# A change to a kernel

A Trainium2 kernel in raw Bass. Each change is traced through the code before it is run; then its result is given, and at the end why.

## The inputs

From the reference program:

~~~python
D_MODEL = 1024
BATCH = 1
SEQ = 512
DEPTH = 2
CHUNK = 64
N_MEM = 256
SB_HEADS = 8
SB_HEAD_DIM = 64
SB_WIDTH = SB_HEADS * SB_HEAD_DIM
SB_BLOCK = 128
CV_WIDTH = D_MODEL // 2
CV_KERNEL = 31
SC_WIDTH = D_MODEL // 2
SC_KERNEL = 3
N_BRANCH = 3
OFF_SB = 0
OFF_CV = OFF_SB + 3 * SB_WIDTH
OFF_SC = OFF_CV + 2 * CV_WIDTH
OFF_GATE = OFF_SC + 3 * SC_WIDTH
IN_WIDTH = OFF_GATE + N_BRANCH * D_MODEL
XA_HEADS = 4
XA_HEAD_DIM = D_MODEL // XA_HEADS
PEER_HEADS = 8
N_KEYS = 128
N_EXPERTS = N_KEYS * N_KEYS
PEER_KEY_DIM = 128
PEER_TOPK = 16
PEER_BLOCK = 128
kernel_name = "hybrid_sb_conformer_shortconv_peer_block"
_drawn_inputs = setup_inputs
def setup_inputs(seed: int = 0) -> dict:
    key = jax.random.key(seed)
    ks = jax.random.split(key, 24)
    f32 = jnp.float32
    nrm = lambda k, shape, s: jax.random.normal(k, shape, f32) * s
    gain = lambda k, shape: 1.0 + 0.01 * jax.random.normal(k, shape, f32)
    L, D = DEPTH, D_MODEL
    return {
        "x": jax.random.normal(ks[0], (BATCH, SEQ, D), f32),
        "mem": jax.random.normal(ks[1], (BATCH, N_MEM, D), f32),
        "norm_mix_g": gain(ks[2], (L, D)),
        "w_in": nrm(ks[3], (L, D, IN_WIDTH), D ** -0.5),
        "conv_dw_w": nrm(ks[4], (L, CV_KERNEL, CV_WIDTH), CV_KERNEL ** -0.5),
        "conv_dw_b": nrm(ks[5], (L, CV_WIDTH), 0.01),
        "conv_ln_g": gain(ks[6], (L, CV_WIDTH)),
        "conv_ln_b": nrm(ks[7], (L, CV_WIDTH), 0.01),
        "sc_w": nrm(ks[8], (L, SC_KERNEL, SC_WIDTH), SC_KERNEL ** -0.5),
        "w_branch": nrm(ks[9], (L, N_BRANCH, SB_WIDTH, D), SB_WIDTH ** -0.5),
        "b_gate": nrm(ks[10], (L, N_BRANCH * D), 0.01),
        "w_out": nrm(ks[11], (L, D, D), D ** -0.5),
        "norm_xa_g": gain(ks[12], (L, D)),
        "norm_mem_g": gain(ks[13], (L, D)),
        "xa_wq": nrm(ks[14], (L, D, D), D ** -0.5),
        "xa_wkv": nrm(ks[15], (L, D, 2 * D), D ** -0.5),
        "xa_wo": nrm(ks[16], (L, D, D), D ** -0.5),
        "norm_ffn_g": gain(ks[17], (L, D)),
        "peer_wq": nrm(ks[18], (L, D, PEER_HEADS * 2 * PEER_KEY_DIM), D ** -0.5),
        "peer_keys": nrm(ks[19], (L, PEER_HEADS, 2, N_KEYS, PEER_KEY_DIM), PEER_KEY_DIM ** -0.5),
        "peer_u": nrm(ks[20], (L, N_EXPERTS, D), D ** -0.5),
        "peer_v": nrm(ks[21], (L, N_EXPERTS, D), PEER_HEADS ** -0.5),
        "final_g": gain(ks[22], (D,)),
    }
def setup_inputs(seed=0):
    import zlib
    import numpy as np
    out = dict(_drawn_inputs(seed))
    spreads = {}
    factors = {'conv_ln_g': 3.082,
     'conv_ln_b': 3.306,
     'b_gate': 3.616,
     'norm_xa_g': 5.547,
     'norm_mem_g': 4.755,
     'final_g': 31.926,
     'norm_ffn_g': 3.615}
    for name, (base, spread) in spreads.items():
        noise = np.random.default_rng([zlib.crc32(name.encode()), seed]).standard_normal(out[name].shape)
        drawn = base * np.exp(spread * noise) if base else spread * noise
        out[name] = __import__('jax').numpy.asarray(drawn.astype(out[name].dtype))
    for name, factor in factors.items():
        out[name] = (out[name] * factor).astype(out[name].dtype)
    return out
~~~

## The kernel

This version passes the check below. Parts that the changes do not touch are left out, as marked.

~~~python
from contextlib import ExitStack
import concourse.bass as bass
from concourse import mybir
P = 128
T = 512
D = 1024
KC = D // P
LAYERS = 2
TB = T // P
N_MEM = 256
MB = N_MEM // P
SB_TILES = 4
# ... lines 13 to 17 left out
PH = 8
LISTS = 2 * PH
NK = 128
TOPK = 16
SEL = PH * TOPK
NEG = -3.0e38
# ... lines 24 to 29 left out
GT = P
DT = T - GT
DB = DT // P
FRONT = 12 + 8 + 12
BACK = 8 + 16 + 8 + 8 + 16
GATES = 3 * KC
PAIRS = NK // 2
FIRST = FRONT // 4 + KC + BACK // 4
GROUPS = P // 16
HALVES = 2 * GROUPS
LEAD = 10
# ... lines 41 to 47 stand in the diff
SELS = (SEL - SEL_EARLY) // (PAIRS // STEPS)
assert SEL_EARLY % GB == 0 and SELS % GB == 0
USES = FIRST + 4 * PAIRS // 4
G1 = FRONT // 4 + KC
ROUNDED = [KC - 1 + 8 + USES - FIRST] * 3 + [8 + USES - FIRST]
STREAM = 4 * PAIRS
HROWS = 16
ROUNDS = 2 * KC
F32 = mybir.dt.float32
F32R = mybir.dt.float32r
# ... lines 58 to 61 left out
AX = mybir.AxisListType
ZW = [T - P * sb for sb in range(TB)]
ZO = [0, 512, 1024, 896]
ZCOLS = sum(ZW)
CONSTS = ("ident", "ones", "negones", "tri", "iota", "negmask", "iota16")
def build_trunk(nc, xT, memT, par_d, const_d, front_d, gates_d, branch_d, back_d, keys_d, expert_d, up_rows, down_rows, outT):
    gate_d = nc.dram_tensor("gate_table", (DB * GROUPS, P, NK, 16), F32, kind="Internal").ap()
    early_d = nc.dram_tensor("early_gelu", (2 * EARLY, P, DT), F32, kind="Internal").ap()
    ctx = ExitStack()
    with ctx:
        def sem(name):
            return ctx.enter_context(nc.semaphore(name))
        top = [(nc.sbuf_base + 63) // 64 * 64]
        def region(size):
            at = top[0]
            top[0] += (size + 31) // 32 * 32
            return at
        def place(name, at, shape, dt):
            return nc.alloc_sbuf_tensor_at(name, [P] + list(shape), dt, offset=at)
# ... lines 81 to 84 left out
        WHI, WLO = region(RING * 4), region(RING * 4)
        whi = place("whi", WHI, [RING], F32R)
        wlo = place("wlo", WLO, [RING], F32R)
        TAIL = 4 * 1024 * 4
        early = (place("early0", RAW + TAIL, [DT], F32), place("early1", WHI + TAIL, [DT], F32))
        selT = place("selT", WLO + TAIL, [3, P], F32)
        h = place("h", region(KC * T * 4), [KC, T], F32)
        XHI, XLO = region(KC * T * 4), region(KC * T * 4)
        xhi = place("xhi", XHI, [KC, T], F32R)
        xlo = place("xlo", XLO, [KC, T], F32R)
        xtok = place("xtok", XHI, [KC, T], F32)[:, :, 0:GT]
        acc = place("acc", XLO, [KC, T], F32)[:, :, 0:GT]
        E = region(24 * T * 4)
        bhi = place("bhi", E, [12, T], F32R)
        blo = place("blo", E + 12 * T * 4, [12, T], F32R)
        sp = place("sp", E + 4 * T * 4, [ZCOLS], F32)
        soft = place("soft", E + 16 * T * 4, [ZCOLS], F32)
        mhi = place("mhi", E + 8192, [KC, N_MEM], F32R)
        mlo = place("mlo", E + 16384, [KC, N_MEM], F32R)
        xvT = place("xvT", E + 24576, [KC, N_MEM], F32)
        xkT = place("xkT", E + 32768, [KC, N_MEM], F32)
        xv = place("xv", E + 40960, [MB, D], F32)
        ohi = place("ohi", E, [KC, T], F32R)
        olo = place("olo", E + 16384, [KC, T], F32R)
# ... lines 109 to 113 left out
        vtok = place("vtok", F + 24576, [TB, T], F32)
# ... lines 115 to 117 left out
        mghi = place("mghi", F, [KC, T], F32R)
        mglo = place("mglo", F + 16384, [KC, T], F32R)
        xqT = place("xqT", F, [KC, T], F32)
        prob = place("prob", F + 16384, [2, TB * N_MEM], F32)
        probT = place("probT", F + 24576, [MB, T], F32)
        gbuf = place("gbuf", E, [2, NK, 16], F32)
        cand = place("cand", E + 16384, [PH, TOPK * TOPK], F32)
        onehot2 = place("onehot2", E + 24576, [HROWS, NK], F32)
        gtile = place("gtile", E, [2, DB * GROUPS, QUAD, 16], F32)
        act_e = place("act_e", E + 24576, [2, 2, DT], F32)
# ... lines 128 to 139 stand in the diff
        vals = place("vals", E + 65536 + 8192, [TB, LISTS, TOPK], F32)
        inds = place("inds", E + 65536 + 12288, [TB, LISTS, TOPK], U32)
        eh = place("eh", E + 65536 + 4096, [2, 2, DT], F32R)
        el = place("el", E + 65536 + 4096 + 2 * 2 * DT * 4, [2, 2, DT], F32R)
        const = place("const", region(6 * 512 + 64), [6 * P + TOPK], F32)
        identb = place("identb", region(256), [P], BF16)
        negmaskb = place("negmaskb", region(256), [P], BF16)
        par = place("par", region(PAR_COLS * 4), [PAR_COLS], F32)
        std = place("std", region(T * 4), [T], F32)
        SQ = region(4 * T * 4)
        sq = place("sq", SQ, [2, T], F32)
        xf = place("xf", SQ + 2 * T * 4, [2, T], F32)
        sg = place("sg", SQ, [3, T], F32)
        pqT = place("pqT", SQ, [2, T], F32)
        rest = place("rest", SQ + 2 * T * 4, [TB, NK], F32)
        UP = region(SB_TILES * (T + 30) * 4 + (T + 2) * 4)
# ... lines 156 to 162 stand in the diff
        ps = ctx.enter_context(nc.psum_tensor("ps", [P, 8, T], F32))
        def acc_bank(tb, half):
            return 2 + 2 * tb + half
        def dot_col(e):
            return small[:, 8 + e % GB:9 + e % GB]
        def gelu_col(e):
            return small[:, 12 + e % GB:13 + e % GB]
        def coef_col(e):
            return small[:, 16 + e % GB:17 + e % GB]
        base_col = small[:, 60:61]
        OUT_BANK = (0, 1, 2, 4, 6, 3, 5, 0)
        def cst(name, w=P):
            k = CONSTS.index(name) * P
            return const[:, k:k + w]
# ... lines 177 to 179 left out
        loaded = [sem(f"loaded{s}") for s in range(4)]
        rounded = [sem(f"rounded{s}") for s in range(4)]
        split = [sem(f"split{s}") for s in range(4)]
        used = [sem(f"used{s}") for s in range(4)]
        x_loaded, par_loaded, const_loaded, mem_loaded, keys_loaded = (
            sem(n) for n in ("x_loaded", "par_loaded", "const_loaded", "mem_loaded", "keys_loaded"))
        consts_ready = sem("consts_ready")
        sq_ready, sq_used, std_ready, xf_ready, xhi_ready, xlo_ready = (
            sem(n) for n in ("sq_ready", "sq_used", "std_ready", "xf_ready", "xhi_ready", "xlo_ready"))
        h_ready = sem("h_ready")
        qkv_copied, vt_done, vt_copied = sem("qkv_copied"), sem("vt_done"), sem("vt_copied")
        z_done, ln_ready, sp_ready, c_done, a_ready, y_done = (
            sem(n) for n in ("z_done", "ln_ready", "sp_ready", "c_done", "a_ready", "y_done"))
        yhi_ready, ylo_ready = sem("yhi_ready"), sem("ylo_ready")
        cv_sig, cv_u, conv_ready = sem("cv_sig"), sem("cv_u"), sem("conv_ready")
        mu_done, dev_ready, dsq_ready, var_done, ln_std, ln_scaled, chi_ready, clo_ready = (
            sem(n) for n in ("mu_done", "dev_ready", "dsq_ready", "var_done", "ln_std", "ln_scaled", "chi_ready", "clo_ready"))
        sc_copied, sc_cx, sc_y, shi_ready, slo_ready = (
            sem(n) for n in ("sc_copied", "sc_cx", "sc_y", "shi_ready", "slo_ready"))
        gate_sig, br_done, br_used, mlo_ready = (sem(n) for n in ("gate_sig", "br_done", "br_used", "mlo_ready"))
        kv_copied, xvt_done, xvt_copied, xq_copied = (sem(n) for n in ("kv_copied", "xvt_done", "xvt_copied", "xq_copied"))
        xs_done, xs_neg, xs_exp, xs_norm, xt_done, xt_copied, xo_done, xohi_ready, xolo_ready = (
            sem(n) for n in ("xs_done", "xs_neg", "xs_exp", "xs_norm", "xt_done", "xt_copied", "xo_done", "xohi_ready", "xolo_ready"))
# ... lines 203 to 208 stand in the diff
        early_stored = [sem(f"early_stored{s}") for s in range(2)]
        w_ready, eh_ready, el_ready = (sem(n) for n in ("w_ready", "eh_ready", "el_ready"))
        gt_loaded = [sem(f"gt_loaded{k}") for k in range(2)]
        act_loaded = [sem(f"act_loaded{k}") for k in range(2)]
        xt_turned, xtok_hi, gidx_ready = sem("xt_turned"), sem("xtok_hi"), sem("gidx_ready")
        u_loaded = [sem(f"u_loaded{k}") for k in range(GB)]
        v_loaded = [sem(f"v_loaded{k}") for k in range(GB)]
        dot_done, coef_ready, axpy_done = sem("dot_done"), sem("coef_ready"), sem("axpy_done")
        down_done, acc_out, acc_out2, acc_turned, h_final = (sem(n) for n in ("down_done", "acc_out", "acc_out2", "acc_turned", "h_final"))
        out_ready, out_stored = sem("out_ready"), sem("out_stored")
# ... lines 219 to 222 left out
        def _(sp_):
# ... lines 224 to 226 left out
            def feed(s, L, use, row, src, width=1024):
                at = eng.snap(row)
                n = eng.snap(L * USES + use)
                eng.wait_ge(split[s], n)
                eng.dma_start(raw[:, SLOT[s]:SLOT[s] + width], src[at]).then_inc(loaded[s], 16)
            with eng.Fori(0, LAYERS) as L:
# ... lines 233 to 243 left out
                XB = (BACK - LISTS) // 4
# ... lines 245 to 285 left out
        def _(pool):
# ... lines 287 to 295 left out
            def low(s, L, count):
                a, b = SLOT[s], SLOT[s] + 1024
                pool.wait_ge(rounded[s], L * ROUNDED[s] + count)
                eng.tensor_tensor(wlo[:, a:b], raw[:, a:b], whi[:, a:b].bitcast(F32), ALU.subtract).then_inc(split[s], 1)
# ... lines 300 to 337 left out
        def _(act):
            A = nc.scalar.activation
# ... lines 340 to 357 left out
            def load_gates(j, q):
                at = act.snap(j * (2 * STEPS) + QUAD * q)
                act.dma_start(gtile[:, q % 2, :, :, :], gate_d[:, :, bass.ds(at, QUAD), :].rearrange("h p a t -> p h a t")).then_inc(gt_loaded[q % 2], 16)
            def load_acts(j, r):
                at = act.snap(j * (2 * STEPS) + 2 * r)
# ... lines 363 to 365 left out
            with act.Fori(0, LAYERS) as L:
# ... lines 367 to 447 left out
                def xs_exps(hd):
                    act.wait_ge(xs_neg, L * XA_HEADS + hd + 1)
                    for tb in range(TB):
                        a = 8 + 4 * (hd % 2) + tb
                        A(prob[:, hd % 2, tb * N_MEM:(tb + 1) * N_MEM],
                          ps[:, tb // 2, (tb % 2) * N_MEM:(tb % 2 + 1) * N_MEM],
                          ACT.Exp, bias=small[:, a:a + 1], accum_out=small[:, a + 8:a + 9]).then_inc(xs_exp, 1)
                def xt_copies(hd):
                    act.wait_ge(xo_done, L * (XA_HEADS * 2) + hd * 2)
                    for m in range(MB):
                        act.wait_ge(xt_done, L * (XA_HEADS * MB) + hd * MB + m + 1)
                        A(probT[:, m, :], ps[:, 4 + m, :], ACT.Copy).then_inc(xt_copied, 1)
                def xo_copies(hd):
                    for c in range(2):
                        act.wait_ge(xo_done, L * (XA_HEADS * 2) + hd * 2 + c + 1)
                        A(ohi[:, 2 * hd + c, :], ps[:, 6 + c, :], ACT.Copy).then_inc(xohi_ready, 1)
# ... lines 464 to 481 left out
                xo_copies(2)
                xt_copies(3)
                xo_copies(3)
                act.wait_ge(h_ready, (L + 1) * ROUNDS)
                norm(L, 3, lambda c: h[:, c, :], T, xhi)
                for l in range(LISTS):
                    panel(l % 4, L, base + 8 + l // 4)
                    if l >= 2:
                        act.wait_ge(score_done, L * LISTS + l - 1)
                    A(pqT[:, l % 2, :], ps[:, l % 4, :], ACT.Copy).then_inc(pq_copied, 1)
                    round_panel(l % 4, L, base + 8 + l // 4 + 1)
                act.wait_ge(xt_turned, L * 2 + 1)
                A(xtok, ps[:, 0:2, :].rearrange("p a (b n) -> p (a b) n", n=GT), ACT.Copy).then_inc(xtok_hi, 1)
                def early_pair(i):
                    for m in range(2):
                        n = 2 * i + m
                        panel(n % 4, L, FIRST + n // 4)
                        act.wait_ge(early_stored[m], (L * EARLY + i) * 16)
                        A(early[m][:, :], ps[:, 5 + m, 0:DT], ACT.Gelu).then_inc(early_ready[m], 1)
# ... lines 501 to 507 stand in the diff
                def row_copies(b, k):
                    y = b * GROUPS + k // 2
                    if k % 2 == 0:
                        act.wait_ge(g_stored[y % 2], (L * (DB * GROUPS // 2) + y // 2) * 16)
# ... lines 512 to 517 stand in the diff
                    act.drain()
                    at = act.snap(j * SELS + (L * 0 + e))
# ... lines 520 to 535 stand in the diff
                    if b + 1 < DB:
                        pick_turn(b + 2)
                    else:
                        for s in range(2):
                            act.wait_ge(g_stored[s], (L + 1) * (DB * GROUPS // 2 * 16))
                        act.nop(nofuse=True)
                        load_gates(L * 0, 0)
                        load_gates(L * 0, 1)
                        load_acts(L * 0, 0)
                        load_acts(L * 0, 1)
                    early_pair(i + HALVES + 1)
                def steps(j, first, last):
                    e = SEL_EARLY
                    for r in range(STEPS):
                        for m in range(2):
                            s = 2 * (r % 2) + m
                            if not (first and r < 2):
                                panel(s, L, j * (STEPS // 2) + (FIRST + PAIRS // 2 + r // 2 - 1))
                                round_panel(s, L, j * (STEPS // 2) + (FIRST + PAIRS // 2 + r // 2))
                        act.wait_ge(w_ready, L * PAIRS + j * STEPS + (r + 1))
                        A(eh[:, r % 2, :, :], weighted[:, :, :], ACT.Copy).then_inc(eh_ready, 1)
                        if first and r == 2:
                            for m in range(2):
                                act.wait_ge(early_stored[m], (L + 1) * (EARLY * 16))
                            act.nop(nofuse=True)
# ... lines 561 to 564 left out
                        while e < SEL_EARLY + SELS * (r + 1) // STEPS:
                            coef(e, j)
                            e += 1
                steps(L * 0, True, False)
                with act.Fori(1, PAIRS // STEPS - 1) as j:
                    steps(j, False, False)
                steps(L * 0 + (PAIRS // STEPS - 1), False, True)
                for half in range(2):
                    for tb in range(2):
                        act.wait_ge(down_done, L * (2 * DB - 1) + half * DB + tb + 1)
                        A(accd[:, tb, half * T:(half + 1) * T], ps[:, acc_bank(tb, half), :], ACT.Copy).then_inc(acc_out, 1)
            norm(LAYERS, 0, lambda c: h[:, c, :], T, None, LAYERS * KC)
        @block.vector
        def _(dve):
            V = nc.vector
            TT, TS, STT = V.tensor_tensor, V.tensor_scalar, V.scalar_tensor_tensor
# ... lines 581 to 583 left out
            def low(n):
                s = n % 4
                a = SLOT[s]
                dve.wait_ge(rounded[s], L * ROUNDED[s] + ((KC - 1 if s < 3 else 0) + 8 + n // 4 + 1))
                TT(wlo[:, a:a + 1024], raw[:, a:a + 1024], whi[:, a:a + 1024].bitcast(F32), ALU.subtract).then_inc(split[s], 1)
# ... lines 589 to 591 left out
            def norm(L, k, src, w, g, lo, hi):
# ... lines 593 to 595 left out
                def low(c):
                    dve.wait_ge(xhi_ready, L * NORMS + k * KC + c + 1)
                    TT(lo[:, c, :], xf[:, c % 2, 0:w], hi[:, c, :].bitcast(F32), ALU.subtract).then_inc(xlo_ready, 1)
# ... lines 599 to 616 left out
            with dve.Fori(0, LAYERS) as L:
# ... lines 618 to 626 left out
                def taps(ct, lo, hi):
                    for k in range(lo, hi):
                        drain()
                        w = pc("cw", ct * CV_TAPS + k)
                        if k == 0:
                            ins = TS(conv[:, ct, :], upad[:, ct, 0:T], w, pc("cb", ct), ALU.mult, ALU.add)
                        else:
                            ins = STT(out=conv[:, ct, :], in0=upad[:, ct, k:k + T], scalar=w, in1=conv[:, ct, :], op0=ALU.mult, op1=ALU.add)
# ... lines 635 to 686 left out
                def merge(dt, order, last):
# ... lines 688 to 698 left out
                    V.tensor_copy(mghi[:, dt, :], sg[:, 0, :])
                    drain()
                    TT(mglo[:, dt, :], sg[:, 0, :], mghi[:, dt, :].bitcast(F32), ALU.subtract).then_inc(mlo_ready, 1)
# ... lines 702 to 705 left out
                def residual(use, part=range(KC)):
                    for i in part:
                        panel(i % 4, L, use + i // 4)
                        TT(h[:, i, :], h[:, i, :], ps[:, i % 4, :], ALU.add).then_inc(h_ready, 1)
# ... lines 710 to 715 left out
                def softmax(hd):
                    a = 8 + 4 * (hd % 2)
                    dve.wait_ge(xs_done, L * XA_HEADS + hd + 1)
                    V.tensor_reduce(small[:, a + 16:a + 20], ps[:, 0:2, :].rearrange("p a (b m) -> p (a b) m", b=2), AX.X, ALU.max)
                    drain()
                    TS(small[:, a:a + 4], small[:, a + 16:a + 20], -1.0, None, ALU.mult).then_inc(xs_neg, 1)
                    dve.wait_ge(xs_exp, (L * XA_HEADS + hd + 1) * TB)
                    V.reciprocal(small[:, a + 24:a + 28], small[:, a + 8:a + 12])
                    drain()
                    for tb in range(TB):
                        TS(prob[:, hd % 2, tb * N_MEM:(tb + 1) * N_MEM], prob[:, hd % 2, tb * N_MEM:(tb + 1) * N_MEM],
                           small[:, a + 24 + tb:a + 25 + tb], None, ALU.mult).then_inc(xs_norm, 1)
                for hd in range(XA_HEADS + 1):
                    if hd < XA_HEADS:
                        softmax(hd)
                    if hd:
                        for c in range(2 * hd - 2, 2 * hd):
                            dve.wait_ge(xohi_ready, L * KC + c + 1)
# ... lines 734 to 739 stand in the diff
                    for tb in range(TB):
                        V.max(vals[:, tb, l, 0:8], scores[tb])
                    drain()
                    for tb in range(TB):
                        V.match_replace(rest[:, tb, :], vals[:, tb, l, 0:8], scores[tb], NEG)
                    for tb in range(TB):
                        V.max_index(inds[:, tb, l, 0:8], vals[:, tb, l, 0:8], scores[tb]).then_inc(score_used, 1)
                    drain()
                    for tb in range(TB):
                        V.max(vals[:, tb, l, 8:16], rest[:, tb, :])
                    drain()
                    for tb in range(TB):
                        V.max_index(inds[:, tb, l, 8:16], vals[:, tb, l, 8:16], rest[:, tb, :])
# ... lines 753 to 803 stand in the diff
                                           op0=ALU.mult, op1=ALU.add, accum_out=dot_col(e)).then_inc(dot_done, 1)
                def axpy(e):
# ... lines 806 to 856 stand in the diff
                            drain()
                    if b + 1 < DB:
                        drain()
                        pick_gaps(b + 2)
                    for m in range(2):
                        low(2 * (i + HALVES) + m)
                    if b + 1 < DB:
                        pick_shares(b + 2, eidx[:, 2, :]).then_inc(pick_ready, 1)
                    for m in range(2):
                        low(2 * (i + HALVES + 1) + m)
                def by_group(x):
                    return x.rearrange("p m (h t) -> p m h t", t=16)
                e = SEL_EARLY
                for r in range(PAIRS):
                    k, q = r % 2, r // 4 % 2
                    drain()
                    dve.wait_ge(act_loaded[k], (L * (PAIRS // 2) + r // 2 + 1) * 16)
                    dve.wait_ge(gt_loaded[q], (L * (PAIRS // 8) + r // 8 + 1) * 16)
                    TT(by_group(weighted[:, :, :]), by_group(act_e[:, k, :, :]),
                       gtile[:, q, :, 2 * (r % 4):2 * (r % 4) + 2, :].rearrange("p h m t -> p m h t"), ALU.mult).then_inc(w_ready, 1)
                    first = e
                    while e < SEL_EARLY + (SEL - SEL_EARLY) * (r + 1) // PAIRS:
                        dot(e)
                        e += 1
                    low(2 * PAIRS + 2 * r)
                    dve.wait_ge(eh_ready, L * PAIRS + r + 1)
                    TT(el[:, k, :, :], weighted[:, :, :], eh[:, k, :, :].bitcast(F32), ALU.subtract).then_inc(el_ready, 1)
                    low(2 * PAIRS + 2 * r + 1)
                    for n in range(first - 1, e - 1):
                        axpy(n)
                        if n + 2 < e:
                            drain()
                drain()
                axpy(SEL - 1)
                for half in range(2):
                    if half:
                        panel(3, L, USES - 1)
                    else:
                        dve.wait_ge(down_done, L * (2 * DB - 1) + 3)
                    V.tensor_copy(accd[:, 2, half * T:(half + 1) * T], ps[:, acc_bank(2, half), :]).then_inc(acc_out2, 1)
                for c in range(KC):
                    dve.wait_ge(acc_turned, L * KC + c + 1)
                    TT(h[:, c, :], h[:, c, :], ps[:, OUT_BANK[c], :], ALU.add).then_inc(h_final, 1)
            dve.wait_ge(std_ready, LAYERS * 4 + 1)
            V.reciprocal(std[:, :], std[:, :])
            drain()
            for c in range(KC):
                STT(out=h[:, c, :], in0=h[:, c, :], scalar=pc("fin_g", c), in1=std[:, :], op0=ALU.mult, op1=ALU.mult).then_inc(out_ready, 1)
        @block.tensor
        def _(pe):
            MM, TR = nc.tensor.matmul, nc.tensor.transpose
            def linear(s, L, use, out, ahi, alo, chunks=range(KC), w0=0, done=None, part=None, each=None, t0=0):
                part = part or range(len(chunks))
                if part[0] == 0:
                    pe.wait_ge(split[s], L * USES + use + 1)
                for i in part:
# ... lines 913 to 916 left out
                    for n, (w, x) in enumerate(((whi, ahi), (whi, alo), (wlo, ahi))):
                        ins = MM(out, w[:, a:a + P], x[:, c, t0:], start=(i == 0 and n == 0), stop=(i == len(chunks) - 1 and n == 2))
                if part[-1] == len(chunks) - 1:
                    ins.then_inc(used[s] if done is None else done, 1)
            def norm(L, k, w):
                for c in range(KC):
                    pe.wait_ge(sq_ready, L * NORMS + k * KC + c + 1)
                    MM(ps[:, 7, 0:w], cst("ones"), sq[:, c % 2, 0:w], start=(c == 0), stop=(c == KC - 1)).then_inc(sq_used, 1)
            pe.wait_ge(consts_ready, 4)
            pe.nop(nofuse=True)
            with pe.Fori(0, LAYERS) as L:
# ... lines 928 to 935 left out
                for b in range(TB):
                    for t in range(SB_TILES):
                        ins = TR(ps[:, 4 + b, t * P:(t + 1) * P], vT[:, t, b * P:(b + 1) * P], cst("ident"))
# ... lines 939 to 951 left out
                for hd in range(SB_HEADS):
                    r, tile = 64 * (hd % 2), hd // 2
                    pe.wait_ge(a_ready, L * SB_HEADS + hd)
                    for sb in range(TB):
                        z = zps[:, ZO[sb]:ZO[sb] + ZW[sb]]
                        MM(z, kT[r:r + 64, tile, sb * P:(sb + 1) * P], qT[r:r + 64, tile, sb * P:T], start=(sb != 3), stop=False, skip_group_check=True)
                        ins = MM(z[:, 0:P], identb[:, :], negmaskb[:, :], start=False, stop=False, skip_group_check=True)
# ... lines 959 to 962 left out
                    for sb in range(TB - 1, -1, -1):
# ... lines 964 to 966 left out
                        ins = MM(z, cst("tri"), sp[:, ZO[sb]:ZO[sb] + ZW[sb]], start=False, stop=True, skip_group_check=True)
# ... lines 968 to 971 left out
                    for sb in range(TB):
                        ins = MM(ps[r:r + 64, 7, sb * P:T], vtok[:, sb, hd * 64:(hd + 1) * 64], soft[:, ZO[sb]:ZO[sb] + ZW[sb]],
# ... lines 974 to 983 left out
                for ct in range(SB_TILES):
                    ins = MM(ps[:, 6, :], cst("ones"), conv[:, ct, :], start=(ct == 0), stop=(ct == SB_TILES - 1))
# ... lines 986 to 1026 left out
                def xa_scores(hd):
                    pe.wait_ge(xs_exp, (L * XA_HEADS + hd) * TB)
                    pe.wait_ge(xq_copied, L * KC + 2 * hd + 2)
                    for tb in range(TB):
                        for c in range(2):
                            ins = MM(ps[:, tb // 2, (tb % 2) * N_MEM:(tb % 2 + 1) * N_MEM],
                                     xqT[:, 2 * hd + c, tb * P:(tb + 1) * P], xkT[:, 2 * hd + c, :], start=(c == 0), stop=(c == 1))
                    ins.then_inc(xs_done, 1)
                def xa_turn(hd):
                    pe.wait_ge(xs_norm, (L * XA_HEADS + hd + 1) * TB)
                    pe.wait_ge(xt_copied, L * (XA_HEADS * MB) + hd * MB)
                    for m in range(MB):
                        for tb in range(TB):
                            a = tb * N_MEM + m * P
                            ins = TR(ps[:, 4 + m, tb * P:(tb + 1) * P], prob[:, hd % 2, a:a + P], cst("ident"))
                        ins.then_inc(xt_done, 1)
                def xa_out(hd):
                    pe.wait_ge(xt_copied, L * (XA_HEADS * MB) + (hd + 1) * MB)
                    pe.wait_ge(xolo_ready, L * KC + 2 * hd)
                    for c in range(2):
                        for m in range(MB):
                            ins = MM(ps[:, 6 + c, :], xv[:, m, (2 * hd + c) * P:(2 * hd + c + 1) * P], probT[:, m, :], start=(m == 0), stop=(m == MB - 1))
# ... lines 1049 to 1053 left out
                for m in range(MB):
                    for c in range(KC):
                        ins = TR(ps[:, 4 + 2 * m + c // 4, (c % 4) * P:(c % 4 + 1) * P], xvT[:, c, m * P:(m + 1) * P], cst("ident"))
# ... lines 1057 to 1099 left out
                def score(l):
# ... lines 1101 to 1103 left out
                    for tb in range(TB):
                        ins = MM(ps[:, 4 + l % 4, tb * NK:(tb + 1) * NK], pqT[:, l % 2, tb * P:(tb + 1) * P], keys[:, l, :], start=True, stop=True)
# ... lines 1106 to 1111 left out
                for n, x in enumerate((xhi, xlo)):
                    for c in range(KC):
                        ins = TR(ps[:, 2 * n + c // 4, (c % 4) * P:(c % 4 + 1) * P], x[:, c, 0:GT].bitcast(F32), cst("ident"))
                    ins.then_inc(xt_turned, 1)
                def early_pair(i, parity, use):
                    for m in range(2):
                        pe.wait_ge(early_ready[m], L * EARLY + i)
                        linear(2 * parity + m, L, FIRST + use, ps[:, 5 + m, 0:DT], xhi, xlo, t0=GT)
                def turn(t):
                    pe.wait_ge(pick_ready, L * DB + t)
                    for q in range(3):
                        ins = TR(ps[:, 4, q * P:(q + 1) * P], eidx[:, q, :], cst("ident"))
# ... lines 1124 to 1132 left out
                for b in range(DB):
                    at = LEAD + b * BLOCK
# ... lines 1135 to 1151 left out
                def down(r, parity, use, first=False, last=False):
                    pe.wait_ge(el_ready, L * PAIRS + r + 1)
                    for m in range(2):
                        s = 2 * parity + m
                        pe.wait_ge(split[s], L * USES + use + (FIRST + PAIRS // 2 + 1))
                        for half in range(2):
                            a = SLOT[s] + half * T
                            for tb in range(DB):
                                w = slice(tb * P, (tb + 1) * P)
                                for q, (x, v) in enumerate(((eh, whi), (eh, wlo), (el, whi))):
                                    ins = MM(ps[:, acc_bank(tb, half), :], x[:, parity, m, w], v[:, a:a + T],
# ... lines 1163 to 1174 left out
                for c in range(KC):
# ... lines 1176 to 1180 left out
                    for t in range(TB):
                        ins = TR(ps[:, OUT_BANK[c], t * P:(t + 1) * P], accd[:, t - 1, c * P:(c + 1) * P] if t else acc[:, c, :], cst("ident"))
                    ins.then_inc(acc_turned, 1)
            norm(LAYERS, 0, T)
def kernel(**inputs):
# ... lines 1186 to 1209 left out
    low = (i[:, None] >= i[None, :]).astype(np.float32)
    const = np.concatenate([
        np.eye(P, dtype=np.float32), np.ones((P, P), np.float32), -np.ones((P, P), np.float32),
        -low, np.tile(i, (P, 1)), low * np.float32(-1e30), np.tile(i[:TOPK], (P, 1))], axis=1)
    L = LAYERS
# ... lines 1215 to 1240 left out
~~~

## The check

Each version is built for the chip and then run in the instruction-level simulator with its race detector on. The run must end, and the outputs must be finite and agree with the reference within bounds. A version can fail by a data race, a semaphore race, a deadlock, NaN or inf, wrong values, a read of memory that it has not written, or a refusal by the build. The simulator fills memory that was never written with NaN and refuses most reads of bytes that still belong to an earlier tile. The race detector takes semaphore waits and drains, with what follows from them, as order. Queue order serves between TensorE's matmuls and transposes, except in the row-tile case below; on another engine it does not order a compute instruction's write after an earlier compute instruction's read, whatever the distance. It also counts as data races, when nothing orders them, two engines on one PSUM bank and 32-partition quadrant, reads included; two matmuls from different row tiles of one tiling mode into one bank and quadrant; and two Pool instructions in which different Q7 cores both read or both write the same 16 partitions, the cores being counted from each operand's start partition. A wait on an engine's compute instruction covers its earlier compute instructions. Most reads of SBUF or PSUM bytes last written under another tensor's name are refused, padding included.

## Change 1, to the kernel above

~~~diff
--- before.py
+++ after.py
@@ -41,7 +41,8 @@
 BLOCK = HALVES + 2
 EARLY = PAIRS
 assert LEAD + DB * BLOCK == EARLY
-SEL_EARLY = DB * HALVES
+SELS_OF = (1, 1, 2)
+SEL_EARLY = sum(SELS_OF) * HALVES
 GB = 4
 QUAD = 8
 STEPS = 16
@@ -128,12 +129,12 @@
         accd = place("accd", E, [DB, D], F32)
         ubuf = place("ubuf", E + 32768, [GB, KC, GT], F32)
         vbuf = place("vbuf", E + 49152, [GB, KC, GT], F32)
-        keys = place("keys", E + 65536, [LISTS, NK], F32)
+        keys = place("keys", E, [LISTS, NK], F32)
         gidx = place("gidx", E + 65536, [SEL], U32)
         gsel = place("gsel", E + 65536 + 512, [SEL], F32)
         weighted = place("weighted", E + 65536 + 1024, [2, DT], F32)
         S = E + 65536 + 4096
-        picks = place("picks", S, [SEL], F32)
+        picks2 = (place("picks0", S, [SEL], F32), place("picks1", S + 3584, [SEL], F32))
         pick_i = place("pick_i", S + 512, [SEL], U32)
         rank = place("rank", S + 1024, [2, SEL], U32)
         eidx = place("eidx", S + 2048, [3, SEL], F32)
@@ -156,7 +157,7 @@
         upad = place("upad", UP, [SB_TILES, T + 30], F32)
         cpad = place("cpad", UP + SB_TILES * (T + 30) * 4, [T + 2], F32)
         mem = place("mem", UP, [KC, N_MEM], F32)
-        lookup = place("lookup", UP, [2, TOPK, TOPK], F32)
+        lookup = place("lookup", UP, [2, 2 * TOPK, TOPK], F32)
         small = place("small", region(64 * 4), [64], F32)
         assert top[0] <= nc.sbuf_usable_end, (top[0], nc.sbuf_usable_end)
         onehot1 = place("onehot1", SQ, [HROWS, NK], F32)
@@ -203,6 +204,7 @@
         pq_copied, score_done, score_used, top_ready = (sem(n) for n in ("pq_copied", "score_done", "score_used", "top_ready"))
         pick_diff, pick_exp, pick_ready, selT_done, selT_ready = (
             sem(n) for n in ("pick_diff", "pick_exp", "pick_ready", "selT_done", "selT_ready"))
+        hot_ready = sem("hot_ready")
         rows_ready, rows_free, g_copied = (sem(n) for n in ("rows_ready", "rows_free", "g_copied"))
         g_stored = [sem(f"g_stored{k}") for k in range(2)]
         early_ready = [sem(f"early_ready{s}") for s in range(2)]
@@ -501,7 +503,7 @@
                         round_panel(n % 4, L, FIRST + n // 4 + 1)
                 def pick_weights(t):
                     act.wait_ge(pick_diff, L * TB + t + 1)
-                    A(picks[:, :], picks[:, :], ACT.Exp).then_inc(pick_exp, 1)
+                    A(picks2[t % 2][:, :], picks2[t % 2][:, :], ACT.Exp).then_inc(pick_exp, 1)
                 def pick_turn(t):
                     act.wait_ge(selT_done, L * DB + t)
                     A(selT[:, :, :].rearrange("p a b -> p (a b)"), ps[:, 4, 0:3 * P], ACT.Copy).then_inc(selT_ready, 1)
@@ -512,6 +514,10 @@
                     for q in range(2 * k, 2 * k + 2):
                         act.wait_ge(rows_free, (L * DB + b) * P + (4 * q + 4 + HROWS))
                         A(gbuf[:, y % 2, :, 4 * (q % 4):4 * (q % 4) + 4], ps[:, q % 4, :].rearrange("p (t n) -> p n t", t=4), ACT.Copy).then_inc(g_copied, 1)
+                def shares(b, k):
+                    act.wait_ge(hot_ready, L * (DB * HALVES) + b * HALVES + k + 1)
+                    for t in range(8 * k, 8 * k + 8):
+                        A(onehot1[:, t % HROWS, :], onehot1[:, t % HROWS, :], ACT.Copy, scale=selT[:, 2, t:t + 1]).then_inc(rows_ready, 1)
                 def coef(e, j=0):
                     act.wait_ge(dot_done, L * SEL + j * SELS + (e + 1))
                     A(gelu_col(e), dot_col(e), ACT.Gelu)
@@ -520,16 +526,22 @@
                     A(coef_col(e), gelu_col(e), ACT.Copy, scale=gsel[:, bass.ds(at, 1)]).then_inc(coef_ready, 1)
                 for i in range(LEAD):
                     early_pair(i)
-                    if i == 3 or i == 7:
+                    if i == 2 or i == 7:
                         pick_weights(i // 4)
                     if i == LEAD - 2:
                         pick_turn(1)
+                e = 0
                 for b in range(DB):
                     i = LEAD + b * BLOCK
+                    shares(b, 0)
                     for k in range(HALVES):
                         early_pair(i + k)
-                        coef(b * HALVES + k)
+                        for _ in range(SELS_OF[b]):
+                            coef(e)
+                            e += 1
                         row_copies(b, k)
+                        if k + 1 < HALVES:
+                            shares(b, k + 1)
                         if k == HALVES - 2 and b + 1 < DB:
                             pick_weights(b + 2)
                     early_pair(i + HALVES)
@@ -734,6 +746,56 @@
                             TT(olo[:, c, :], ps[:, 6 + c % 2, :], ohi[:, c, :].bitcast(F32), ALU.subtract).then_inc(xolo_ready, 1)
                 residual(FRONT // 4 + KC + 8)
                 norm(L, 3, lambda c: h[:, c, :], T, "ffn_g", xlo, xhi)
+                def pick(t, k):
+                    picks = picks2[t % 2]
+                    drain()
+                    if k % 4 < 2:
+                        hd = k // 4 * 2 + k % 4
+                        a, z = slice(hd * TOPK, hd * TOPK + 8), slice(hd * TOPK + 8, (hd + 1) * TOPK)
+                        c3 = cand[:, hd, :].rearrange("p (i j) -> p i j", i=TOPK)
+                        TT(c3, vals[:, t, 2 * hd, :].unsqueeze(2).to_broadcast([P, TOPK, TOPK]),
+                           vals[:, t, 2 * hd + 1, :].unsqueeze(1).to_broadcast([P, TOPK, TOPK]), ALU.add)
+                        drain()
+                        V.max(picks[:, a], cand[:, hd, :])
+                        drain()
+                        V.max_index(pick_i[:, a], picks[:, a], cand[:, hd, :])
+                        V.match_replace(cand[:, hd, :], picks[:, a], cand[:, hd, :], NEG)
+                        drain()
+                        V.max(picks[:, z], cand[:, hd, :])
+                        drain()
+                        V.max_index(pick_i[:, z], picks[:, z], cand[:, hd, :])
+                        return
+                    two = slice(k // 4 * 2 * TOPK, (k // 4 * 2 + 2) * TOPK)
+                    l4 = lookup[:, :, :, :].rearrange("p q (h k) j -> p q h k j", h=2)
+                    i4 = inds[:, t, k // 4 * 4:k // 4 * 4 + 4, :].rearrange("p (h q) j -> p q h j", q=2)
+                    def chosen(q):
+                        TT(l4[:, q], l4[:, q], i4[:, q].unsqueeze(2).to_broadcast([P, 2, TOPK, TOPK]), ALU.mult)
+                    if k % 4 == 2:
+                        TS(rank[:, 0, two], pick_i[:, two], 4, None, ALU.logical_shift_right)
+                        TS(rank[:, 1, two], pick_i[:, two], TOPK - 1, None, ALU.bitwise_and)
+                        drain()
+                        TT(lookup[:, :, :, :], rank[:, :, two].unsqueeze(3).to_broadcast([P, 2, 2 * TOPK, TOPK]),
+                           cst("iota16", TOPK).unsqueeze(1).unsqueeze(1).to_broadcast([P, 2, 2 * TOPK, TOPK]), ALU.is_equal)
+                        drain()
+                        chosen(0)
+                    else:
+                        chosen(1)
+                        drain()
+                        V.tensor_reduce(eidx[:, 0:2, two], lookup[:, :, :, :], AX.X, ALU.add)
+                def pick_gaps(t):
+                    p3 = picks2[t % 2][:, :].rearrange("p (h k) -> p h k", k=TOPK)
+                    V.tensor_copy(small[:, 40:48], p3[:, :, 0])
+                    drain()
+                    TT(p3, p3, small[:, 40:48].unsqueeze(2).to_broadcast([P, PH, TOPK]), ALU.subtract).then_inc(pick_diff, 1)
+                def pick_shares(t, out):
+                    p3 = picks2[t % 2][:, :].rearrange("p (h k) -> p h k", k=TOPK)
+                    dve.wait_ge(pick_exp, L * TB + t + 1)
+                    V.tensor_reduce(small[:, 48:56], p3, AX.X, ALU.add)
+                    drain()
+                    V.reciprocal(small[:, 40:48], small[:, 48:56])
+                    drain()
+                    return TT(out.rearrange("p (h k) -> p h k", k=TOPK), p3,
+                              small[:, 40:48].unsqueeze(2).to_broadcast([P, PH, TOPK]), ALU.mult)
                 for l in range(LISTS):
                     hold(score_done, L * LISTS + l + 1)
                     scores = [ps[:, 4 + l % 4, tb * NK:(tb + 1) * NK] for tb in range(TB)]
@@ -753,51 +815,8 @@
                     if l >= LISTS - 4:
                         low(l - (LISTS - 4))
                     drain()
-                def pick(t, k):
-                    hd = k // 2
-                    a, z = slice(hd * TOPK, hd * TOPK + 8), slice(hd * TOPK + 8, (hd + 1) * TOPK)
-                    both = slice(hd * TOPK, (hd + 1) * TOPK)
-                    drain()
-                    if k % 2 == 0:
-                        c3 = cand[:, hd, :].rearrange("p (i j) -> p i j", i=TOPK)
-                        TT(c3, vals[:, t, 2 * hd, :].unsqueeze(2).to_broadcast([P, TOPK, TOPK]),
-                           vals[:, t, 2 * hd + 1, :].unsqueeze(1).to_broadcast([P, TOPK, TOPK]), ALU.add)
-                        drain()
-                        V.max(picks[:, a], cand[:, hd, :])
-                        drain()
-                        V.max_index(pick_i[:, a], picks[:, a], cand[:, hd, :])
-                        V.match_replace(cand[:, hd, :], picks[:, a], cand[:, hd, :], NEG)
-                        drain()
-                        V.max(picks[:, z], cand[:, hd, :])
-                        drain()
-                        V.max_index(pick_i[:, z], picks[:, z], cand[:, hd, :])
-                    else:
-                        TS(rank[:, 0, both], pick_i[:, both], 4, None, ALU.logical_shift_right)
-                        TS(rank[:, 1, both], pick_i[:, both], TOPK - 1, None, ALU.bitwise_and)
-                        drain()
-                        for q in range(2):
-                            TT(lookup[:, q, :, :], rank[:, q, both].unsqueeze(2).to_broadcast([P, TOPK, TOPK]),
-                               cst("iota16", TOPK).unsqueeze(1).to_broadcast([P, TOPK, TOPK]), ALU.is_equal)
-                        drain()
-                        for q in range(2):
-                            TT(lookup[:, q, :, :], lookup[:, q, :, :],
-                               inds[:, t, 2 * hd + q, :].unsqueeze(1).to_broadcast([P, TOPK, TOPK]), ALU.mult)
-                        drain()
-                        for q in range(2):
-                            V.tensor_reduce(eidx[:, q, both], lookup[:, q, :, :], AX.X, ALU.add)
-                p3 = picks[:, :].rearrange("p (h k) -> p h k", k=TOPK)
-                def pick_gaps(t):
-                    V.tensor_copy(small[:, 40:48], p3[:, :, 0])
-                    drain()
-                    TT(p3, p3, small[:, 40:48].unsqueeze(2).to_broadcast([P, PH, TOPK]), ALU.subtract).then_inc(pick_diff, 1)
-                def pick_shares(t, out):
-                    dve.wait_ge(pick_exp, L * TB + t + 1)
-                    V.tensor_reduce(small[:, 48:56], p3, AX.X, ALU.add)
-                    drain()
-                    V.reciprocal(small[:, 40:48], small[:, 48:56])
-                    drain()
-                    return TT(out.rearrange("p (h k) -> p h k", k=TOPK), p3,
-                              small[:, 40:48].unsqueeze(2).to_broadcast([P, PH, TOPK]), ALU.mult)
+                    if l >= LISTS // 2:
+                        pick(0, l - LISTS // 2)
                 def dot(e):
                     dve.wait_ge(u_loaded[e % GB], (L * (SEL // GB) + e // GB + 1) * 16)
                     V.tensor_tensor_reduce(out=ubuf[:, e % GB, :, :], in0=ubuf[:, e % GB, :, :], in1=xtok, scale=1.0, scalar=0.0,
@@ -806,51 +825,52 @@
                     dve.wait_ge(v_loaded[e % GB], (L * (SEL // GB) + e // GB + 1) * 16)
                     dve.wait_ge(coef_ready, L * SEL + e + 1)
                     STT(out=acc, in0=vbuf[:, e % GB, :, :], scalar=coef_col(e), in1=acc, op0=ALU.mult, op1=ALU.add).then_inc(axpy_done, 1)
-                for k in range(HALVES):
-                    pick(0, k)
-                    if k == HALVES - 1:
+                n = 0
+                for t, k in [(0, k) for k in range(LISTS // 2, HALVES)] + [(1, k) for k in range(HALVES)]:
+                    pick(t, k)
+                    n += 1
+                    if (t, k) == (0, HALVES - 1):
                         drain()
                         STT(out=eidx[:, 2, :], in0=eidx[:, 0, :], scalar=float(NK), in1=eidx[:, 1, :], op0=ALU.mult, op1=ALU.add)
                         pick_gaps(0)
                         drain()
                         TS(gidx[:, :], eidx[:, 2, :], base_col, None, ALU.add).then_inc(gidx_ready, 1)
-                    if k % 4 == 3:
-                        low(4 + k // 4 * 2)
-                        low(5 + k // 4 * 2)
-                drain()
-                TS(base_col, base_col, float(NK * NK), None, ALU.add)
-                dve.wait_ge(xtok_hi, L + 1)
-                dve.wait_ge(xt_turned, L * 2 + 2)
-                TT(xtok, xtok, ps[:, 2:4, :].rearrange("p a (b n) -> p (a b) n", n=GT), ALU.add)
-                V.memset(acc, 0.0)
-                pick_shares(0, gsel[:, :])
-                for k in range(HALVES):
-                    pick(1, k)
-                    if k == HALVES - 1:
+                        drain()
+                        TS(base_col, base_col, float(NK * NK), None, ALU.add)
+                        dve.wait_ge(xtok_hi, L + 1)
+                        dve.wait_ge(xt_turned, L * 2 + 2)
+                        TT(xtok, xtok, ps[:, 2:4, :].rearrange("p a (b n) -> p (a b) n", n=GT), ALU.add)
+                        V.memset(acc, 0.0)
+                    if (t, k) == (1, HALVES - 1):
                         drain()
                         pick_gaps(1)
-                    if k % 4 == 3:
-                        low(12 + k // 4 * 2)
-                        low(13 + k // 4 * 2)
+                    if n % 3 == 0:
+                        low(2 * (n // 3 + 1))
+                        low(2 * (n // 3 + 1) + 1)
+                    if n == 12:
+                        pick_shares(0, gsel[:, :])
                 pick_shares(1, eidx[:, 2, :]).then_inc(pick_ready, 1)
-                def onehots(b, k, part):
-                    for t in range(8 * k + part.start, 8 * k + part.stop):
-                        dve.wait_ge(rows_free, (L * DB + b) * P + (t + 1))
-                        TS(onehot2[:, t % HROWS, :], cst("iota"), selT[:, 1, t:t + 1], None, ALU.is_equal)
-                        TS(onehot1[:, t % HROWS, :], cst("iota"), selT[:, 0, t:t + 1], selT[:, 2, t:t + 1],
-                           ALU.is_equal, ALU.mult).then_inc(rows_ready, 1)
+                def onehots(b, k):
+                    at = 8 * k % HROWS
+                    dve.wait_ge(rows_free, (L * DB + b) * P + (8 * k + 8))
+                    for q, hot in ((1, onehot2), (0, onehot1)):
+                        ins = TT(hot[:, at:at + 8, :], selT[:, q, 8 * k:8 * k + 8].unsqueeze(2).to_broadcast([P, 8, NK]),
+                                 cst("iota").unsqueeze(1).to_broadcast([P, 8, NK]), ALU.is_equal)
+                    ins.then_inc(hot_ready, 1)
+                e = 0
                 for b in range(DB):
                     i = LEAD + b * BLOCK
                     hold(selT_ready, L * DB + b + 1)
                     for k in range(HALVES):
-                        e = b * HALVES + k
                         low(2 * (i + k))
-                        dot(e)
-                        onehots(b, k, range(0, 4))
-                        low(2 * (i + k) + 1)
-                        onehots(b, k, range(4, 8))
-                        if e:
-                            axpy(e - 1)
+                        onehots(b, k)
+                        for n in range(SELS_OF[b]):
+                            dot(e)
+                            if n == 0:
+                                low(2 * (i + k) + 1)
+                            if e:
+                                axpy(e - 1)
+                            e += 1
                         if b + 1 < DB:
                             pick(b + 2, k)
                         else:
~~~

### Trace

1. Hunks in order.
- `SELS_OF = (1, 1, 2)`, `SEL_EARLY` 48 to 64.
- `keys` from E+65536 to E; `picks` becomes two buffers at S and S+3584.
- `lookup` doubles to 4096 bytes at UP.
- New semaphore `hot_ready`.
- ACT: `pick_weights` by `t % 2`; new `shares` scales `onehot1` and increments `rows_ready`; `pick_weights(0)` after pair 2; `SELS_OF[b]` coefs per k.
- DVE: `pick` moves before the score loop and handles two heads per lookup; block 0 picks start at l = 8; lows come every third pick; `onehots` makes 8 rows with broadcast TTs; `dot`/`axpy` run `SELS_OF[b]` times per k.

2. Counts. 4*16 = 64 early selections; `SELS` = (128-64)//4 = 16; both are divisible by 4. The later loop issues 64*(r+1)//64, one dot per r, and starts at e = 64. `axpy(first - 1)` at r = 0 is axpy(63), which the last early trip leaves open. Consistent.

3. Bytes near S = E+69632. `picks0` takes 0-512, `pick_i` 512-1024, `rank` 1024-2048, `eidx` 2048-3584, `picks1` 3584-4096. S+4096 = E+73728 is where `vals` begins. No overlap among these. `keys` at E ends at E+8192, below `cand` at E+16384, so picks during scoring do not touch it. `gbuf` at E is written only after PE rows, which follow the scores in the DVE's pick chain.

4. Does the keys load run over `ohi`, which also starts at E? The DMA and its wait are in left-out lines, so its order against the output projection cannot be shown. No finding rests on it.

5. Picks inside scoring. At l = 8, k = 0 reads lists 0 and 1; k = 1 reads 2 and 3; k = 5 at l = 13 reads 6 and 7; k = 7 at l = 15 does the second lookup. All were written earlier, with a drain at the head of `pick`. After the loop k = 12 and 13 read lists 12 to 15. `i4` splits four lists as (h q), list = 4*(k//4)+2h+q, matching head 2*(k//4)+h. Shapes [P,2,32,16] and [P,2,16,16] have three free dims, as `by_group` does. Legal.

6. `lookup` order: equality TT, drain, `chosen(0)`, the next pick's drain, `chosen(1)`, drain, reduce. Closed by those drains. `pick_gaps(0)` drains between the copy to small 40:48 and its use, and again before `gidx`; the added drain precedes the `base_col` update.

7. Lows: n = 3, 6, ..., 24 give 4,5 up to 18,19, the same set as before. Low(8) at n = 9 needs ACT's `early_pair(2)`, which precedes `pick_weights(0)`. Low(10) at n = 12 needs `early_pair(3)`, after `pick_diff` raised at n = 8. The `pick_exp` wait at n = 12 is then reachable. Low(18) needs `early_pair(7)`, whose panels 14 and 15 were lowered at n = 18. No cycle.

8. Does ACT read `selT` in `shares` soon after writing it itself? `pick_turn` raises `selT_ready`; DVE holds on it, then raises `hot_ready`; ACT waits for that. The RAW is ordered. For the rewrite by the next `pick_turn`, `row_copies(b, 15)` waits for `rows_free` base+144, which counts PE finishing row 127, itself behind `rows_ready`. The WAR closes through that wait.

9. One-hot slots. k = 0 writes slots 0-7 and waits for 8; k = 2 waits for 24, which is the old per-row requirement for t = 23. `hot_ready` sits on the `onehot1` TT, second in order, and covers `onehot2`. ACT raises `rows_ready` once per row, 128 per block as before. PE's consuming wait is left out but its count is unchanged.

10. Progress of the loop. At b = 0, k = 0 ACT waits for `hot_ready` 1, and DVE needs only low(20) and the one-hots. `early_pair(10)` needs low(21), after dot(0). At b = 2, k = 0: dot(32), low, axpy(31), dot(33), axpy(32). The last waits for coef(32), after `early_pair(46)`, whose lows are both issued. No deadlock shows.

11. Is `acc` ordered between the two axpys of one trip at b = 2? The code is `STT(out=acc, in0=vbuf..., in1=acc, ...)`, reading and writing the same bytes. For b = 0 and 1 there is one per k, and `pick(b + 2, k)` opens with `drain()`. At b = 2 the trip ends in the `else:` drain, once per k, outside the inner loop. Inside it, axpy(31) is followed by dot(33) and axpy(32), and neither `dot` nor `axpy` contains a drain. `low(2 * (i + k) + 1)` has none either, and it stands before axpy(31).

12. Could a wait order it? axpy(32) waits for `coef_ready` L*128+33. ACT's coef(32) waits for `dot_done` 33, that is dot(32), issued before axpy(31). It therefore says nothing of axpy(31). ACT could only have learned of axpy(31) through its own increment of `axpy_done` or an increment after it, and coef(32) needs none. Its `early_pair(46)` needs low(93), also issued before axpy(31).

13. Could the gathers order it? `v_loaded` for 32 is for slot 0, whose former user is axpy(28). `u_loaded` for 33 is for slot 1, last used by selection 29. The Pool's waits are left out, but with `GB` = 4 slots neither reuse needs axpy(31). Gather u(32) could not need axpy(31) either, since dot(32) precedes it. An unseen stricter wait on u(33) or v(32) would be an escape.

14. The Trainium skill's VectorE page states that the per-op DRAIN does not make a same-engine read-after-write safe. It reports that one intervening op removed the stale read on silicon, but the detector counts only waits and explicit drains, so dot(33) does not serve. The later loop writes `axpy(n)` then `drain()` between neighbours, which this inner loop lacks. The pattern recurs: k = 1 has axpy(33), axpy(34), and so on through k = 15 with axpy(61), axpy(62).

15. Other new accesses: `coef` twice per k uses columns e%4, distinct for neighbours, and DVE has waited on coefs within two of the current dot before reusing a column. ACT reads `onehot1` under its own name. PE's hand-off is through ACT.

16. Weighing. The build looks legal and no cycle appears. The unordered write and re-read of `acc` is met in layer 0 at block 2, k = 0, whatever the schedule, since the check is on ordering, and values would likely still be right in simulation. The keys placement stays an open, unseen risk of the same kind. The forecast is a data race on `acc` between consecutive axpys.

Verdict before the run: it fails with a data race (chance of passing: 12 in 100).

### Result

The version failed with a data race.

~~~text
RaceCondition: Single-core race (core 0)
READ(acc_59) without proper synchronization with prior op WRITE(acc_59) which is DVE instruction #1256, but this READ is only synchronized with DVE instructions through #1255.
Prior Instruction I-10845 : DVE TensorScalarPtr wait:S[coef_ready]>=R[DVE_tmp_10842] out=[dt.float32@acc_59_set:[[4096, 128], [512, 8], [1, 128]]] in=[dt.float32@vbuf_91_set+3072:[[4096, 128], [1, 1024]], dt.float32@small_119_set+19:[[64, 128], [1, 1]], dt.float32@acc_59_set:[[4096, 128], [512, 8], [1, 128]]] op0=AluOpType.mult reverse0=False op1=AluOpType.add reverse1=False apply_transpose=False is_tensor_scalar_addr=False is_scalar_tensor_tensor=True is_tensor_tensor_scan=False negate_second_output=False  update:S[axpy_done]++1
Current Instruction I-10852 : DVE TensorScalarPtr wait:S[coef_ready]>=R[DVE_tmp_10849] out=[dt.float32@acc_59_set:[[4096, 128], [512, 8], [1, 128]]] in=[dt.float32@vbuf_91_set:[[4096, 128], [1, 1024]], dt.float32@small_119_set+16:[[64, 128], [1, 1]], dt.float32@acc_59_set:[[4096, 128], [512, 8], [1, 128]]] op0=AluOpType.mult reverse0=False op1=AluOpType.add reverse1=False apply_transpose=False is_tensor_scalar_addr=False is_scalar_tensor_tensor=True is_tensor_tensor_scan=False negate_second_output=False  update:S[axpy_done]++1
~~~

## Trying a fix

Step 11 of the trace found this. The prior write, with `vbuf` +3072 and `small` +19, is axpy(31), DVE #1256. The current read, with `vbuf` +0 and `small` +16, is axpy(32), ordered only through #1255. A drain before each trip's second `axpy` is needed.

~~~diff
--- before.py
+++ after.py
@@ -869,4 +869,6 @@
                             if n == 0:
                                 low(2 * (i + k) + 1)
+                            else:
+                                drain()
                             if e:
                                 axpy(e - 1)
~~~

At b = 2 the drain follows axpy(31) and dot(33) and precedes axpy(32), and likewise in all sixteen trips. The `else` branch's drain orders one trip from the next. Only a DVE drain is added, so no semaphore count or space total moves and no wait cycle can form. What remains is a fault hidden behind this one, in the left-out gather waits or in the `keys` load of layer 1. A pass is more likely than not. Chance of passing: 80 in 100.

The patched version passed the check.

The run confirms that the missing drain was the only fault the check met, though the patched version was not run on a chip. The patch cures it: at b = 2 each trip's second `axpy` now follows a drain, and both selections per trip stay.

## Why change 1 failed

The check takes only waits and drains as order for a Vector read after a Vector write. Before the change each k had at most one `axpy`, and the drain that opens `pick`, or the one in the `else` branch, separated it from the next.

On a chip, the Trainium skill's VectorE page calls an unsynchronised read after write unsafe, but measured that one intervening DVE op removes the stale read. dot(33) intervenes, so harm is unlikely for this pair (not run).

The trace in hindsight. Step 11 decided it, and steps 12 and 13 closed the waits that might have helped. Step 13 rested partly on unseen Pool waits; the failing run settles that none of them ordered this pair. The second risk, `keys` at E in steps 4 and 16, was an open doubt. The patched version keeps `keys` at E and passes, so under this check the placement is no fault, though the left-out lines that order the load stay unseen.

To carry over. When a change raises how often an accumulating Vector instruction runs within one loop trip, check that a drain or a wait covering the previous one stands between each two, not merely once per trip.
